# A change to a kernel

A Trainium2 kernel in Tile. Each change is traced through the code before it is run; then its result is given, and at the end why.

## The inputs

From the reference program:

~~~python
D_MODEL = 2048
BATCH = 1
SEQ = 256
DEPTH = 1
EPS = 1e-6
N_BRANCH = 3
BRANCH_WIDTH = D_MODEL // 4
SGU_GROUPS = 8
SGU_GROUP_DIM = BRANCH_WIDTH // SGU_GROUPS
SGU_CHUNK = 128
MOBA_HEADS = 8
MOBA_HEAD_DIM = BRANCH_WIDTH // MOBA_HEADS
MOBA_BLOCK = 256
MOBA_TOPK = 3
MOBA_QBLOCK = 64
POOL_WINDOWS = (2, 4, 8, 16)
POOL_GROUPS = 4
POOL_GROUP_DIM = BRANCH_WIDTH // POOL_GROUPS
IN_SPLIT_POINTS = tuple(BRANCH_WIDTH * i for i in range(1, 7))
IN_WIDTH = 6 * BRANCH_WIDTH + N_BRANCH * D_MODEL
D_FF = 11 * D_MODEL // 4
CONV_WIDTH = 3
N_MOD = 6
_first_inputs = first_inputs
_narrow_inputs = first_inputs
N_META = 16
MLA_HEADS = 16
Q_LORA = 512
KV_LORA = 512
QK_NOPE = 128
QK_ROPE = 64
V_HEAD = 128
ROPE_THETA = 10000.0
Q_BLOCK = 128
SSM_WIDTH = 1024
SSM_GROUP = 16
SSM_GROUPS = SSM_WIDTH // SSM_GROUP
SSM_STATE = 64
DT_MIN = 1e-3
DT_MAX = 1e-1
N_BRANCH_2 = 2
D_FF_2 = -(-8 * D_MODEL // (3 * 256)) * 256
OFF_Q = Q_LORA
OFF_KV = OFF_Q + KV_LORA
def setup_inputs(seed=0):
    out = dict(first_inputs(seed))
    for name, value in second_inputs(seed + 1).items():
        if name != "x":
            out[name + "_2"] = value
    return out
def setup_inputs(seed=0):
    import zlib
    import numpy as np
    out = dict(_drawn_inputs(seed))
    spreads = {}
    factors = {'meta_tokens_2': 8.0,
     'norm_mix_2': 8.0,
     'w_in_2': 4.114,
     'norm_q_2': 8.0,
     'w_q_up_2': 8.0,
     'norm_kv_2': 8.0,
     'w_kv_up_2': 7.282,
     'w_attn_proj_2': 7.275,
     'ssm_lambda_re_2': 64.0,
     'ssm_lambda_im_2': 64.0,
     'ssm_log_step_2': 64.0,
     'ssm_b_re_2': 64.0,
     'ssm_b_im_2': 64.0,
     'ssm_c_re_2': 64.0,
     'ssm_c_im_2': 64.0,
     'ssm_d_2': 5.05,
     'w_glu_val_2': 4.436,
     'w_glu_gate_2': 8.0,
     'w_out_2': 3.797,
     'norm_ffn_2': 64.0,
     'norm_final_2': 7.662}
    for name, (base, spread) in spreads.items():
        noise = np.random.default_rng([zlib.crc32(name.encode()), seed]).standard_normal(out[name].shape)
        drawn = base * np.exp(spread * noise) if base else spread * noise
        out[name] = __import__('jax').numpy.asarray(drawn.astype(out[name].dtype))
    for name, factor in factors.items():
        out[name] = (out[name] * factor).astype(out[name].dtype)
    return out
~~~

## The kernel

This version passes the check below. Parts that the changes do not touch are left out, as marked.

~~~python
from contextlib import ExitStack
import math
import numpy as np
import concourse.bass as bass
import concourse.tile as tile
from concourse import mybir
FT = mybir.dt.float32
FR = mybir.dt.float32r
AF = mybir.ActivationFunctionType
OP = mybir.AluOpType
AX = mybir.AxisListType
D = 2048
# ... lines 13 to 64 left out
    A["rows"] = np.ascontiguousarray(np.stack([b_in[512:1024], b_in[2048:2560], arr("sgu_norm_g")[0]]))
    A["frows"] = np.ascontiguousarray(np.stack([arr("c")[0], arr("norm_final_2")]))
    A["w_ada"] = np.ascontiguousarray(arr("w_ada")[0].T).reshape(6, 16, 128, D)
    w = arr("w_in")[0]
    cols = [512, 2048, 0, 2560, 1024, 1536, 3072, 3584, 4096, 4608]
    A["w_st"] = np.ascontiguousarray(np.stack([pkt(w[:, o:o + 512]) for o in cols], axis=1))
    A["w_in"] = pk(w[:, 5120:])
    A["sgu_w"] = np.ascontiguousarray(arr("sgu_w")[0].transpose(2, 0, 1))
    A["sgu_b"] = np.ascontiguousarray(
        np.repeat(arr("sgu_b")[0][:, None, :], 64, axis=1).reshape(4, 128, 128).transpose(1, 0, 2))
    A["pool_w"] = np.ascontiguousarray(arr("pool_w")[0].transpose(1, 0, 2))
    for n in ("sgu", "moba", "pool"):
        A[f"w_{n}_out"] = pkn(arr(f"w_{n}_out")[0], 512)
    A["w_out"] = pks(arr("w_out")[0])
    wu = arr("w_up")[0].reshape(D, 2, 44, 128).transpose(0, 2, 1, 3).reshape(D, 88 * 128)
    A["w_up"] = pk(wu)
    A["w_down"] = pkd(arr("w_down")[0])
    A["meta"] = arr("meta_tokens_2")
    w = arr("w_in_2")[0]
    kr = w[:, 1024:1088]
    A["w_in2"] = pk(np.concatenate([w[:, 512:1024], w[:, :512], kr, kr, w[:, 1088:]], axis=1))
    w = arr("w_q_up_2")[0].reshape(512, 16, 192)
    A["w_qn"] = pkn(w[:, :, :128].reshape(512, 2048), 512)
    A["w_qr"] = pkn(w[:, :, 128:].reshape(512, 1024), 512)
    w = arr("w_kv_up_2")[0].reshape(512, 16, 256)
    A["w_kn"] = pkn(w[:, :, :128].reshape(512, 2048), 512)
    A["w_vv"] = pkn(w[:, :, 128:].reshape(512, 2048), 512)
    A["w_ap"] = pk(arr("w_attn_proj_2")[0])
    A["w_gv"] = pkn(arr("w_glu_val_2")[0], 256)
    A["w_gg"] = pkn(arr("w_glu_gate_2")[0], 256)
    A["w_out2"] = pks(arr("w_out_2")[0])
    A["w_ff"] = pk(np.stack([arr("w_ffn_gate_2")[0].reshape(D, 44, 128),
                             arr("w_ffn_up_2")[0].reshape(D, 44, 128)], axis=2).reshape(D, 88 * 128))
    A["w_fd"] = pkd(arr("w_ffn_down_2")[0])
    def st(v):
        return v.reshape(32, 128).T
    ls = np.repeat(arr("ssm_log_step_2")[0][:, None], 64, axis=1)
    dd = np.tile(arr("ssm_d_2")[0].reshape(32, 32).T, (4, 1))
    A["s5v"] = np.ascontiguousarray(np.stack(
        [st(arr("ssm_lambda_re_2")[0]), st(arr("ssm_lambda_im_2")[0]), st(ls), dd], axis=1))
    s5m = np.zeros((128, 4, 32, 32), f)
    for i_, (n, tr) in enumerate((("b_re", (1, 0, 2)), ("b_im", (1, 0, 2)), ("c_re", (2, 0, 1)),
                                  ("c_im", (2, 0, 1)))):
        a = arr(f"ssm_{n}_2")[0]
        a = a.reshape((32, 2) + a.shape[1:])
        for g in range(2):
            s5m[g * 64:g * 64 + 64, i_, :, g * 16:g * 16 + 16] = a[:, g].transpose(tr)
    A["s5m"] = s5m
    i = np.arange(128)
    A["ident"] = np.eye(128, dtype=f)
    dm = np.full((128, 384), NEG, f)
    dist0 = i[None, :] - i[:, None]
    dm[:, :128] = np.where(dist0 <= 0, 8.0 * dist0, NEG)
    j = np.arange(256)
    dist1 = j[None, :] - (i[:, None] + 128)
    dm[:, 128:] = np.where(dist1 <= 0, 8.0 * dist1, NEG)
    A["moba_d"] = dm
    A["tril"] = (i[:, None] <= i[None, :]).astype(f)
    rc = np.zeros((128, 4, 16), f)
    for g, wd in enumerate((2, 4, 8, 16)):
        rc[:, g] = 1.0 / np.minimum(np.arange(16) + 1, wd).astype(f)
    A["pool_rc"] = rc
    mk = np.zeros((128, 416), f)
    mk[:, :144] = np.where(np.arange(144)[None, :] <= i[:, None] + 16, 0.0, NEG)
    mk[:, 144:] = np.where(np.arange(272)[None, :] <= i[:, None] + 144, 0.0, NEG)
    A["mla_mask"] = mk
    freqs = (10000.0 ** (-(np.arange(32, dtype=f) / f(32)).astype(np.float64))).astype(f)
    ang = (np.arange(TM, dtype=f)[:, None] * freqs[None, :]).astype(f)
    co, si = np.cos(ang.astype(np.float64)).T.astype(f), np.sin(ang.astype(np.float64)).T.astype(f)
    A["rope"] = np.ascontiguousarray(np.stack(
        [np.concatenate([co] * 4), np.concatenate([si, -si, si, -si])], axis=1))
    return A
class Kernel:
    def __init__(self, ctx, tc, ins, out):
        self.tc, self.nc, self.ins, self.out = tc, tc.nc, ins, out
        pool = lambda n, b, **k: ctx.enter_context(tc.tile_pool(name=n, bufs=b, **k))
        self.cp = pool("cp", 1)
        self.wp = pool("wp", 4)
        self.pp = pool("pp", 1)
        self.ps = pool("ps", 4, space=bass.MemoryType.PSUM)
# ... lines 145 to 151 stand in the diff
        self.units = []
        self.evq, self.side, self.bg, self.bgn, self.bga = [], [], [], 0, 0.0
        self.sda = 0.0
        self.nstep = 0
        self.whole = False
    def name(self, p):
# ... lines 158 to 164 stand in the diff
    def small(self, w, n="sm", b=6):
        return self.pp.tile([128, w], FT, name=self.name(n), tag=f"sm{w}", bufs=b)
    def act_tile(self, t=T):
        return self.pg(FR, "act")[:, :2 * t].rearrange("p (a t) -> p a t", a=2)
    def psm(self):
        return self.ps.tile([128, 512], FT, name=self.name("pm"), tag="pm", bufs=4)
    def pss(self):
        return self.ps.tile([128, 512], FT, name=self.name("pd"), tag="pd", bufs=4)
    def row(self, i, a, b):
        src = self.ins["frows"]
        return bass.AP(tensor=src.tensor, offset=src.offset + i * D + a, ap=[[0, 128], [1, b - a]])
    def add_item(self, ap, work=None):
        self.items.append((ap, work))
        return len(self.items) - 1
    def load_to(self, n):
        while self.loaded < min(n, len(self.items)):
            ap = self.items[self.loaded][0]
            _, k, m = ap.shape
            t = self.wp.tile([128, 2048], FT, name=self.name("raw"), tag="raw", bufs=self.NRAW)
            v = t[:, :k * m].rearrange("p (k m) -> p k m", k=k)
            self.nc.sync.dma_start(v, ap)
            self.raw[self.loaded] = v
            self.loaded += 1
    def split_piece(self, whole=False):
        nc = self.nc
        i = self.split
        work = self.items[i][1]
        if self.half == 0:
            self.load_to(i + 3)
        r = self.raw[i]
        k, m = r.shape[1], r.shape[2]
        whole = whole and work is None and self.half == 0
        ks = slice(0, (k + 1) // 2) if self.half == 0 else slice((k + 1) // 2, k)
        if whole:
            ks = slice(0, k)
        if work is not None:
            work(r)
            self.half = 1
        else:
            if self.half == 0:
                th = self.wp.tile([128, 2048], FR, name=self.name("wh"), tag="wh", bufs=self.NW)
                tl = self.wp.tile([128, 2048], FR, name=self.name("wl"), tag="raw", bufs=self.NRAW)
                self.wt[i] = (th[:, :k * m].rearrange("p (k m) -> p k m", k=k),
                              tl[:, :k * m].rearrange("p (k m) -> p k m", k=k))
            vh, vl = self.wt[i]
            nc.scalar.activation(vh[:, ks], r[:, ks], AF.Copy)
            nc.vector.tensor_tensor(vl[:, ks], r[:, ks], vh[:, ks], op=OP.subtract)
        self.half += 2 if whole else 1
        if self.half == 2:
            self.half = 0
            self.raw.pop(i)
            self.split += 1
    def split_to(self, n):
        while self.split < min(n, len(self.items)):
            self.split_piece()
    def ahead_to(self, last, n):
        while n and last < len(self.items):
            n -= self.items[last][1] is None
            last += 1
        return last
    @staticmethod
    def later(n):
        for _ in range(n):
            yield
    def unit(self, items, fn, ahead=3, pump=1, stages=4, bg=True, flush=False, pieces=4):
        self.units.append((items, fn, ahead, pump, stages, bg, flush, pieces))
    def call(self, fn):
        self.unit([], fn, pump=0)
    def advance(self):
        for g in list(self.evq):
            try:
                next(g)
            except StopIteration:
                self.evq.remove(g)
    def flush(self):
        while self.evq:
            self.advance()
    def pipe(self, n, step, stages, ready):
        begun, slot, nxt = {}, 0, 0
        depth = max(o for o, _ in stages)
# ... lines 245 to 392 left out
        for (a, b), dg in zip(segs, dgs):
            nc.tensor.matmul(p[:, a:b], self.ones[:b - a, :], dg, start=True, stop=True, skip_group_check=True)
        yield
        yield
        return p
    def rstd_tok(self, s, a, m=128):
        nc = self.nc
        r = self.small(4, "rt")[:, :1]
        nc.vector.tensor_reduce(r[:m], s[:m, a * 4:a * 4 + 4], axis=AX.X, op=OP.add)
        nc.scalar.activation(r[:m], r[:m], AF.Sqrt, bias=self.eps[:m], scale=1.0 / D)
        nc.vector.reciprocal(r[:m], r[:m])
        return r
    def diag(self, r, j, m=128):
        d = self.hp(n="dg")[:m, :m]
        self.nc.vector.tensor_scalar(d, self.ident[:m, :m], r[:m, j:j + 1], None, op0=OP.mult)
        return d
    def sqacc(self, src, s, col, m=128):
        q = self.pg(n="jk")[:m, :src.shape[-1]]
        self.nc.scalar.activation(q, src, AF.Square, accum_out=s[:m, col:col + 1])
    def lazy_t(self, src, dg, scale, bias, meta=None, fill=0):
        nc = self.nc
        off = 0 if meta is None else NM
        t = T + off
        ps, made, mt = {}, {}, {}
        def half(k, a):
            if k not in ps:
                ps[k] = self.pss()
            o = ps[k][:, a * 128:a * 128 + 128]
            i = src[a][k // 4][:, (k % 4) * 128:(k % 4) * 128 + 128]
            if dg[a] is None:
                nc.tensor.transpose(o, i, self.ident)
            else:
                nc.tensor.matmul(o, i, dg[a], start=True, stop=True, skip_group_check=True)
        def begin():
            for k in range(3):
                half(k, 0)
            p = self.pss()
            if meta is not None:
                for k in range(16):
                    nc.tensor.matmul(p[:, k * NM:k * NM + NM],
                                     meta[0][k // 4][:NM, (k % 4) * 128:(k % 4) * 128 + 128], meta[1],
                                     start=True, stop=True, skip_group_check=True)
                mt[0] = self.hp(n="mt")[:, :16 * NM].rearrange("p (k t) -> p k t", k=16)
                nc.vector.tensor_tensor(mt[0], p[:, :16 * NM].rearrange("p (k t) -> p k t", k=16),
                                        self.vs("norm_mix", 0, 16)[:, :, None].to_broadcast([128, 16, NM]),
                                        op=OP.mult)
            w = self.fill_w
            p = self.psm() if fill else None
            for _ in range(fill):
                nc.tensor.matmul(p, w[:, 0, :128], w[:, 0], start=True, stop=True, skip_group_check=True)
        def tr(k):
            if k == 0:
                begin()
            for a in range(2):
                if a or k > 2:
                    half(k, a)
            p = ps.pop(k)[:, :T]
            xt = self.act_tile(t)
            if meta is not None:
                nc.vector.tensor_copy(xt[:, 0, :NM], mt[0][:, k])
                nc.vector.tensor_tensor(xt[:, 1, :NM], mt[0][:, k], xt[:, 0, :NM], op=OP.subtract)
            if bias is None:
                nc.scalar.activation(xt[:, 0, off:], p, AF.Copy, scale=scale(k))
                nc.vector.scalar_tensor_tensor(xt[:, 1, off:], p, scale(k), xt[:, 0, off:].bitcast(FT),
                                               op0=OP.mult, op1=OP.subtract)
            else:
                self.affine_split(xt, p, scale(k), bias(k), k)
            if k == 15:
                mt.clear()
            made[k] = xt
        def X(k):
            for j in range(len(made), min(k + 3, 16)):
                tr(j)
            return made[k]
        return X, made
    def setup(self):
        nc, ins = self.nc, self.ins
        c = lambda w, n: self.cp.tile([128, w], FT, name=n)
        self.ident, self.ones = c(128, "ident"), c(128, "ones")
        self.vec, self.mod, self.eps = c(NV, "vecs"), c(96, "mod"), c(1, "eps")
# ... lines 473 to 478 stand in the diff
    def table(self, func):
        self.nc.scalar.activation(self.scr, self.scr, func)
    def v(self, n, i=0):
        o = VOFF[n] + i
        return self.vec[:, o:o + 1]
    def vs(self, n, a, b):
        o = VOFF[n]
        return self.vec[:, o + a:o + b]
    def m(self, seg, k):
        return self.mod[:, seg * 16 + k:seg * 16 + k + 1]
    def ada(self, seg, n):
        def work(r):
            o = r[:, 0]
            self.nc.vector.scalar_tensor_tensor(o, o, 0.5, self.cond, op0=OP.mult, op1=OP.mult,
                                                accum_out=self.m(seg, n))
        return self.ins["w_ada"][seg, n].rearrange("p (a k) -> p a k", a=1), work
    def ada_rows(self, seg, q, store, gname):
        nc = self.nc
        a = seg * 16 + q * 4
        c = self.mod[:, a:a + 4]
        nc.vector.tensor_tensor(c, c, self.vs("b_ada", a, a + 4), op=OP.add)
        nc.vector.tensor_tensor(c, c, self.vs(gname, q * 4, q * 4 + 4), op=OP.mult)
        d = self.pg(n="ad")[:, :512]
        for n in range(4):
            nc.vector.tensor_scalar(d[:, n * 128:n * 128 + 128], self.ident, c[:, n:n + 1], None, op0=OP.mult)
        for _ in range(6):
            yield
        p = self.pss()
        nc.tensor.matmul(p, self.ones, d, start=True, stop=True, skip_group_check=True)
        yield
        g = self.pg(n="gp")[:, :512]
        nc.scalar.activation(g, p, AF.Copy)
        store[q] = g
    def sprinkle(self, n):
        self.nada += n
        while self.nada >= 1 and self.more:
            self.nada -= 1
            self.add_item(*self.more.pop(0))
    def start(self):
        nc, ins = self.nc, self.ins
        self.gp1, self.gp2 = {}, {}
        self.nada, self.more = 0, []
        NB = self.NB
        first = lambda a, b: [self.ada(seg, n) for n in range(a, b) for seg in (1, 0)]
        for it in first(0, 2):
            self.add_item(*it)
        for q in range(1, 4):
            self.more += first(q * 4, q * 4 + 4)
        for n in range(16):
            self.more += [self.ada(4, n), self.ada(3, n)]
        self.more += [self.ada(2, n) for n in range(16)]
        self.more += [self.ada(5, n) for n in range(16)]
        self.h, self.xt = [], []
        self.vtok, self.vatt = [None] * 2, [None] * 2
        self.u, self.z, self.q, self.k = ([None] * 4 for _ in range(4))
        self.mg = [None] * 16
        part = {}
        H = lambda k: self.h[k]
        held = {}
        ORD = ((3, 4, 5, 6, 7, 8, 9), (8, 9, 2, 3, 4, 5, 6, 7, 0, 1), (0, 1, 4, 5, 6, 7, 8, 9, 2, 3), (2, 3, 0, 1, 4, 5, 6, 7, 8, 9))
        def products(q, i, a=0, b=4, hold=False, pool=self.psm):
            it = self.add_item(ins["w_st"][q, i][:, a:b])
            def f(w):
                new = i not in held
                if new:
                    held[i] = [pool() for _ in range(2)]
                ps = held[i]
                for j in range(4):
                    for kk in range(a, b):
                        k = q * 4 + kk
                        if i < 2:
                            if j < 2:
                                self.mmtok(ps[j], w, H, k, slice(j * 128, j * 128 + 128), new and kk == a,
                                           not hold and kk == b - 1, kk - a)
                        else:
                            self.mm3(ps[j // 2][:, (j % 2) * T:(j % 2) * T + T], w, H, k,
                                     new and kk == a and (not hold or j % 2 == 0), not hold and kk == b - 1,
                                     cols=slice(j * 128, j * 128 + 128), kw=kk - a)
                if not hold:
                    return ev(held.pop(i))
            def ev(ps):
                wide = i < 2 or i >= 6
                src = ps if wide else [ps[j // 2][:, (j % 2) * T:(j % 2) * T + T] for j in range(4)]
                if i not in part:
                    part[i] = [self.pg(n="pt")[:, :512] for _ in src] if wide else [self.hp(n="pt")[:, :T] for _ in src]
# ... lines 564 to 663 left out
    def start_run(self):
        nc, ins = self.nc, self.ins
        self.x = [[self.pg(n="x")[:, :512] for _ in range(4)] for _ in range(2)]
        s = self.small(16)
        self.cond = self.wp.tile([128, 2048], FT, name=self.name("cond"), tag="raw", bufs=self.NRAW)
# ... lines 669 to 677 left out
        for q in range(4):
            c = self.cond[:, q * 512:q * 512 + 512]
            t = self.pg(n="th")[:, :512]
# ... lines 681 to 700 left out
        def rows():
            self.rows = [self.pg(n="row")[:, :512] for _ in range(3)]
# ... lines 703 to 775 left out
    def sgu(self):
# ... lines 777 to 779 left out
        w = [self.pg(n="sw")[:, :512].rearrange("p (g t) -> p g t", g=4) for _ in range(2)]
        sb = self.pg(n="sb")[:, :512].rearrange("p (f t) -> p f t", f=4)
# ... lines 782 to 787 left out
        for a in range(2):
# ... lines 789 to 793 left out
            q = self.pg()[:, :512]
# ... lines 795 to 826 left out
    def poolb(self):
        nc, ins = self.nc, self.ins
        pw = self.pg(n="pw")[:, :512].rearrange("p (g d) -> p g d", g=4)
# ... lines 830 to 860 left out
    def moba(self):
        nc, ins = self.nc, self.ins
        dm = self.pg(n="dm")[:, :384]
# ... lines 864 to 875 left out
        def s2(h):
            p = st.pop(("p", h))
            sm = self.pg()[:, :384]
# ... lines 879 to 892 left out
        def s3(h):
# ... lines 894 to 897 left out
            pt = self.pg()[:, :384]
# ... lines 899 to 989 left out
    def block1_out(self):
# ... lines 991 to 996 left out
        def fn(b):
            def g(a, p):
# ... lines 999 to 1004 left out
                o = self.pg(n="y")[:, :512]
# ... lines 1006 to 1022 left out
    def load_tok(self, src):
        x = [[self.pg(n="x")[:, :512] for _ in range(4)] for _ in range(2)]
# ... lines 1025 to 1094 left out
    def ffn1(self):
# ... lines 1096 to 1125 left out
        def evac(c, b):
            def g(a, p):
# ... lines 1128 to 1140 left out
                o = self.pg(n="y")[:, :512]
# ... lines 1142 to 1158 left out
        def tail():
            self.x = self.load_tok(self.x1d)
            self.meta = [self.pg(n="me")[:NM, :512] for _ in range(4)]
# ... lines 1162 to 1290 left out
    def rope_tables(self):
        nc, ins = self.nc, self.ins
        self.ropec, self.ropes = self.hp(n="rc"), self.hp(n="rs")
        self.mmask = self.pg(n="mk")[:, :416]
# ... lines 1295 to 1306 left out
    def attention2(self):
# ... lines 1308 to 1332 left out
        for hg in range(4):
# ... lines 1334 to 1338 left out
            for i, tok in enumerate((slice(0, 16), slice(16, 144), slice(144, 272))):
# ... lines 1340 to 1345 left out
                def ev(hg, p, m):
                    t = self.pg(n="vv")[:m, :512]
# ... lines 1348 to 1354 left out
    def mla(self):
# ... lines 1356 to 1369 left out
        def s2(h):
            p = st.pop(("p", h))
            sm = self.pg(n="sm")[:, :416]
# ... lines 1373 to 1388 left out
        def s3(h):
# ... lines 1390 to 1395 left out
            pt, pmt = self.pg(n="pt")[:, :384], self.hp(n="pmt")[:16, :T]
# ... lines 1397 to 1425 left out
    def s5_prep(self):
# ... lines 1427 to 1429 left out
        par, wk = self.pg(n="s5p"), self.pg(n="s5w")
# ... lines 1431 to 1501 left out
        for g in range(8):
            tl = slice(g * 4, g * 4 + 4)
            mats = self.pg(n="s5m")[:, :512].rearrange("p (i t c) -> p i t c", i=4, t=4)
# ... lines 1505 to 1509 left out
            sc = self.pg(n="s5c")
            B0, B1, nci, v1 = (v4(sc[:, i * 128:(i + 1) * 128]) for i in range(4))
            t1, t2 = self.pg(n="s5u"), self.pg(n="s5u")
# ... lines 1513 to 1515 left out
            BA = [v44(self.pg(n="BA")) for _ in range(2)]
# ... lines 1517 to 1532 left out
            CA = [v44(self.pg(n="CA")) for _ in range(2)]
# ... lines 1534 to 1555 left out
            Tt = v44(self.pg(n="Tm"))
# ... lines 1557 to 1564 left out
            for part in range(2):
                bt = self.pg(n="BT")[:, :512]
# ... lines 1567 to 1572 left out
    def s5(self):
# ... lines 1574 to 1576 left out
        for q in range(4):
# ... lines 1578 to 1580 left out
            t = self.pg(n="U4").rearrange("p (t c) -> p t c", t=8)
# ... lines 1582 to 1586 left out
        X = [self.wp.tile([128, 2048], FT, name=self.name("X"), tag="raw", bufs=self.NRAW)
# ... lines 1588 to 1592 left out
        def bt_load(g):
            if g < 8:
                bts[g] = [self.pg(n="BT")[:, :512] for _ in range(2)]
# ... lines 1596 to 1631 left out
        def m_load(g):
            if g < 8:
                mts[g] = [self.pg(n="MT")[:, :512] for _ in range(3)]
# ... lines 1635 to 1641 left out
        for g in range(8):
            m_load(g + 2)
            mt = mts.pop(g)
            if g % 2 == 0:
                p = self.pss()
                yt = self.pg(n="yt")[:, :512].rearrange("p (t c) -> p t c", t=8)
# ... lines 1648 to 1686 left out
    def block2_out(self):
# ... lines 1688 to 1695 left out
        for i in range(8):
            ig = self.add_item(ins["w_gg"][i])
            iv = self.add_item(ins["w_gv"][i])
            for it, kind in ((ig, 0), (iv, 1)):
                for jj in range(2):
# ... lines 1701 to 1709 left out
                    def ev(n, p, kind):
# ... lines 1711 to 1715 left out
                        else:
# ... lines 1717 to 1722 left out
                            if n % 2 == 0:
                                m2p[0] = self.pg(n="m2")
# ... lines 1725 to 1806 left out
    def ffn2(self):
# ... lines 1808 to 1842 left out
        def tail():
            self.gf = [self.pg(n="gf")[:, :512] for _ in range(4)]
# ... lines 1845 to 1885 left out
~~~

## The check

Each version is built for the chip and then run in the instruction-level simulator with its race detector on. The run must end, and the outputs must be finite and agree with the reference within bounds. A version can fail by a data race, a semaphore race, a deadlock, NaN or inf, wrong values, a read of memory that it has not written, or a refusal by the build. The simulator fills memory that was never written with NaN and refuses most reads of bytes that still belong to an earlier tile. Tile gives a tile its slot at its first write; tiles of one tag take their slots in the order in which the code first writes them, while other ready work may be reordered; a deadlock over slots is found when the kernel is built. The race detector takes semaphore waits and drains, with what follows from them, as order. Queue order serves between TensorE's matmuls and transposes, except in the row-tile case below; on another engine it does not order a compute instruction's write after an earlier compute instruction's read, whatever the distance. It also counts as data races, when nothing orders them, two engines on one PSUM bank and 32-partition quadrant, reads included; two matmuls from different row tiles of one tiling mode into one bank and quadrant; and two Pool instructions in which different Q7 cores both read or both write the same 16 partitions, the cores being counted from each operand's start partition. A wait on an engine's compute instruction covers its earlier compute instructions. Most reads of SBUF or PSUM bytes last written under another tensor's name are refused, padding included.

## Change 1, to the kernel above

~~~diff
--- before.py
+++ after.py
@@ -145,7 +145,7 @@
         self.dp = pool("dp", 1, space=bass.MemoryType.DRAM)
         ctx.enter_context(tc.manual_schedule())
         self.NB = 3
-        self.NPG, self.NHP, self.NRAW, self.NW = 35, 20, 9, 4
+        self.NPG, self.NHP, self.NRAW, self.NW = 36, 26, 9, 4
         self.uid = 0
         self.items, self.raw, self.wt = [], {}, {}
         self.loaded = self.split = self.half = 0
@@ -158,7 +158,7 @@
         self.uid += 1
         return f"{p}{self.uid}"
     def pg(self, dt=FT, n="pg"):
-        t = self.pp.tile([128, 640], dt, name=self.name(n), tag="pg", bufs=self.NPG)
+        t = self.pp.tile([128, 576], dt, name=self.name(n), tag="pg", bufs=self.NPG)
         return t[:, :544]
     def hp(self, dt=FT, n="hp"):
         return self.pp.tile([128, 272], dt, name=self.name(n), tag="hp", bufs=self.NHP)
@@ -473,6 +473,8 @@
         self.s5sv, self.a4 = c(128, "s5sv"), c(64, "a4")
         self.hb, self.A1, self.A2 = c(72, "hb"), c(16, "A1"), c(16, "A2")
         self.scr = c(1, "scr")
+        self.pad = c(80, "pad")
+        nc.vector.memset(self.pad, 0.0)
         nc.vector.memset(self.ones, 1.0)
         nc.vector.memset(self.eps, EPS)
         nc.vector.memset(self.scr, 1.0)
~~~

### Trace

1. The diff, hunk by hunk.
 - Hunk 1: `self.NPG, self.NHP` go from 35, 20 to 36, 26. This touches the slot counts of tags "pg" and "hp" in pool `pp`; `NRAW` 9 and `NW` 4 stay.
 - Hunk 2: the "pg" tile goes from `[128, 640]` to `[128, 576]` fp32; the returned view stays `t[:, :544]`.
 - Hunk 3: a new constant tile `pad`, `[128, 80]` fp32 in pool `cp`, with a VectorE memset to 0.0.

2. Space of "pg". Before: 640 × 4 = 2560 bytes, times 35 = 89600. After: 576 × 4 = 2304 bytes, times 36 = 82944. Tile pads SBUF tiles to 32×128B, which per partition is 32 bytes; 2304 / 32 = 72 and 2560 / 32 = 80, so both are whole. The change is −6656 bytes per partition.

3. Space of "hp". 272 × 4 = 1088 bytes, 1088 / 32 = 34, whole. Before 20 × 1088 = 21760; after 26 × 1088 = 28288. The change is +6528.

4. Space of `pad`. 80 × 4 = 320 bytes, with `cp` at bufs 1; 320 / 32 = 10. The change is +320. Sum: −6656 + 6528 + 320 = +192 bytes per partition. Does this overrun the limit? The visible large terms: raw 9 × 8192 = 73728, wh 4 × 8192 = 32768, pg 82944, hp 28288, together 217728 bytes. The Trainium skill's SBUF page gives 224 KiB active, about 208 KiB usable after the 16 KiB descriptor scratch: 208 × 1024 = 212992. The visible terms before the change were 73728 + 32768 + 89600 + 21760 = 217856, already above 212992 in code that passes, so that scratch is evidently not reserved at 16 KiB here. The count must be set against 224 KiB = 229376 less whatever is still reserved.

5. Remaining terms against 229376. Visible small tags: ident and ones 512 each, mod 384, eps 32, s5sv 512, a4 256, hb 288, A1 and A2 64 each, scr 32: 2656 bytes. `vec` is NV × 4, with NV in left-out lines. "sm4" 6 × 32 = 192, "sm16" 6 × 64 = 384. Sum after: 217728 + 2656 + 320 + 576 = 221280, leaving 8096 for `vecs`, other `small` widths, unseen tags and whatever is still reserved. NV must hold at least norm_mix 16, b_ada 96 and further vectors; several hundred columns would cost 1 to 2 KiB. The total cannot be formed from printed lines; the growth is 192 bytes. Only if the passing version lay within 192 bytes of the limit would the build refuse it. The exact slack stands in left-out lines.

6. Does any user of "pg" go past column 544, or rely on 640? `pg` returns `t[:, :544]`, so callers see 544 columns at most; 576 ≥ 544. The widest use is `act_tile(t)`: `[:, :2 * t]`, and with t = T + NM = 256 + 16 = 272, 2 × 272 = 544. `self.pg(n="s5p")`, `"s5c"` and `"U4"` take the view of 544: `sc[:, i * 128:(i + 1) * 128]` for i = 3 ends at 512. `rearrange("p (t c) -> p t c", t=8)` gives c = 68 from 544, independent of the allocation. A row pitch baked in by hand would matter; the only hand-built pattern printed is `row`, on DRAM `frows`, which uses D. No printed line reaches columns 544 to 575.

7. Does the row width alter address alignment? 2304 is a multiple of 32 as was 2560, so fp32 and fp32r starts stay multiples of 4, the element-size rule of the SBUF page.

8. Slots and deadlock. "pg" has 36 ≥ 35 and "hp" 26 ≥ 20. Tiles of a tag are first written in code order; with more slots, a tile needing a slot needs fewer earlier tiles released than before. Could more slots create a cycle? With N slots the n-th first write waits on a release among earlier tiles; adding slots only weakens that wait, so every order workable with 35 and 20 remains workable. Could a printed count depend on `NPG` or `NHP`? The visible uses are only `bufs=self.NPG` and `bufs=self.NHP`; others could only stand in left-out lines.

9. Stale data through changed reuse. A different slot under a tile changes which old bytes it inherits. In most reads a tile's unwritten columns are refused under either count, and the reads are unchanged, so no read becomes newly unwritten. Semaphores for reuse come from Tile, and `manual_schedule` does not alter the tile history on which releases rest.

10. `pad`: `nc.vector.memset(self.pad, 0.0)` writes all 80 columns on VectorE into SBUF, fp32, legal. `self.pad` is read nowhere in the printed lines. Its neighbour is `nc.vector.memset(self.ones, 1.0)`, on other bytes. The name `pad` collides with no printed attribute; `c(80, "pad")` names a new default tile in `cp`, and its release depends on the memset alone.

11. Weighing. No order, bank or value changes; the one open risk is H, a growth of 192 bytes against a slack that cannot be summed. The riskiest access is the 544-column view in the narrower tile, closed by `return t[:, :544]` with 576 allocated. The forecast is a pass.

Verdict before the run: it passes the check (chance of passing: 85 in 100).

### Result

The version passed the check.

## Why change 1 passed

A near version deadlocked:

~~~text
DeadlockException: Deadlock detected!
Tile hp1148_8596 (needed by I-8606, InstActivation from kernel.py::1106) is waiting for a slot of tag 'hp' of pool 'pp' (bufs=18); all of that tag's slots are held by hp1141_8545, hp1147_8593, ya1073_8120, ya1074_8121, ya1075_8124, ya1076_8125, ya1095_8245, ya1096_8246, ya1097_8249, ya1098_8250, ya1114_8372, ya1115_8373, ya1116_8376, ya1117_8377, ya1131_8486, ya1132_8487, ya1133_8490, ya1134_8491.
If the tiles on a line above must be live at the same time, raise bufs= for their tag or give some of them another tag.
  line 1880, in kernel: with tile.TileContext(nc) as tc:
~~~

From that version to this one:

~~~diff
--- before.py
+++ after.py
@@ -146,5 +146,5 @@
         ctx.enter_context(tc.manual_schedule())
         self.NB = 3
-        self.NPG, self.NHP, self.NRAW, self.NW = 36, 18, 9, 4
+        self.NPG, self.NHP, self.NRAW, self.NW = 36, 26, 9, 4
         self.uid = 0
         self.items, self.raw, self.wt = [], {}, {}
@@ -159,5 +159,5 @@
         return f"{p}{self.uid}"
     def pg(self, dt=FT, n="pg"):
-        t = self.pp.tile([128, 640], dt, name=self.name(n), tag="pg", bufs=self.NPG)
+        t = self.pp.tile([128, 576], dt, name=self.name(n), tag="pg", bufs=self.NPG)
         return t[:, :544]
     def hp(self, dt=FT, n="hp"):
@@ -474,4 +474,6 @@
         self.hb, self.A1, self.A2 = c(72, "hb"), c(16, "A1"), c(16, "A2")
         self.scr = c(1, "scr")
+        self.pad = c(80, "pad")
+        nc.vector.memset(self.pad, 0.0)
         nc.vector.memset(self.ones, 1.0)
         nc.vector.memset(self.eps, EPS)
~~~

The place most likely to break is the slot supply of tag "hp". The near version ran `self.NPG, self.NHP = 36, 18` and the build stopped: tile hp1148_8596 waits for a slot while all 18 are held, sixteen by `ya…` tiles and two by hp1141_8545 and hp1147_8593. So more than 18 hp tiles must be live together there. The message gives the remedy for that case: raise `bufs=` for the tag, or give some of the tiles another tag.

This version sets `NHP` to 26, above the passing 20, so the supply only grows. The space comes from "pg": 640 × 4 × 35 = 89600 bytes falls to 576 × 4 × 36 = 82944, which is 6656 less; hp grows by 6 × 1088 = 6528, and `pad` adds 320. The net growth is 192 bytes per partition, and the build accepted it.

The narrower tile holds because `return t[:, :544]` bounds every printed user, and 544 is at most 576; `act_tile` reaches 2 × 272 = 544. `pad` is written once, and no printed line reads it.

The passing kernel was protected from the near version's deadlock by its 20 slots. Whether 19 would do is not run.

On a chip. No chip run of this version is shown, and a pass in the simulator leaves that open.

The trace in hindsight. The forecast was right. Step 8 decided the slots, steps 2 to 4 and 6 the space and the view; their sums recount correctly. Step 4 concludes the scratch is "evidently not reserved at 16 KiB here". The visible terms of the passing kernel do sum to 217856, above 212992, so that inference stands. Step 9 says "unwritten columns are refused under either count": by the check most reads are refused where the bytes belong to an earlier tile, and a read of memory that the version has not written can be a failure too. Either can fail the version, and the reads are unchanged, so its conclusion stands. Its claim about `manual_schedule` rests on no printed line. Step 11's "No order" overstates: more slots change the waits for slots, as step 8 says, and a new memset joins VectorE's work; what holds is that no needed order is lost. Step 5 left the slack open since NV stands in left-out lines; the result settles that 192 bytes more fit.

To carry over. When slot counts and tile width are traded within one pool, check that no tag falls below its peak of live tiles, that the returned view still fits the narrower tile, and add the byte changes together.
